# A change to a kernel

A Trainium2 kernel in Tile. Each change is traced through the code before it is run; then its result is given, and at the end why.

## The inputs

From the reference program:

~~~python
D_MODEL = 1024
BATCH = 1
SEQ = 1024
DEPTH = 2
CTX_LEN = 256
GRID_W = 64
BLOCK = 128
WINDOW = 128
ROPE_BASE = 10000.0
NORM_EPS = 1e-6
NEG_INF = -1e30
F32 = jnp.float32
MIX_W = D_MODEL
RW_HEAD = 64
RW_W = MIX_W // 4
RW_HEADS = RW_W // RW_HEAD
RW_DECAY_LORA = 32
RW_ICLR_LORA = 32
RW_GATE_LORA = 64
RW_GN_EPS = 64e-5
DF_W = MIX_W // 4
DF_HEADS = 4
DF_V = DF_W // DF_HEADS
DF_QK = DF_V // 2
GQ_W = MIX_W - RW_W - DF_W
GQ_HEAD = 64
GQ_HEADS = GQ_W // GQ_HEAD
GQ_KV = 2
GQ_GROUP = GQ_HEADS // GQ_KV
D_FF = ((8 * D_MODEL // 3 + 127) // 128) * 128
IN_SIZES = (RW_W, RW_W, RW_W, RW_GATE_LORA, 2 * RW_DECAY_LORA, 2 * RW_ICLR_LORA,
            DF_HEADS * 2 * DF_QK, DF_HEADS * 2 * DF_QK, DF_W,
            GQ_HEADS * GQ_HEAD, GQ_KV * GQ_HEAD, GQ_KV * GQ_HEAD)
IN_W = sum(IN_SIZES)
kernel_name = 'hybrid_rwkv7_diffattn_swa_prefix_dit'
_first_inputs = setup_inputs
_narrow_inputs = setup_inputs
~~~

The reference program's inputs, by name, type and shape:

~~~text
x: float32 [1, 1024, 1024]
c: float32 [1, 1024]
ctx: float32 [1, 256, 1024]
c_ctx: float32 [1024]
ada_w: float32 [2, 1024, 6144]
ada_b: float32 [2, 6144]
norm_g: float32 [2, 4, 1024]
w_in: float32 [2, 1024, 2496]
w_out: float32 [2, 1024, 1024]
rw_conv: float32 [2, 3, 768]
rw_w0: float32 [2, 2, 256]
rw_w_up: float32 [2, 2, 32, 256]
rw_a0: float32 [2, 2, 256]
rw_a_up: float32 [2, 2, 32, 256]
rw_g_up: float32 [2, 64, 256]
rw_k_k: float32 [2, 256]
rw_k_a: float32 [2, 256]
rw_r_k: float32 [2, 4, 64]
rw_ln_g: float32 [2, 256]
rw_ln_b: float32 [2, 256]
df_lambda: float32 [2, 4, 32]
df_norm_g: float32 [2, 64]
gq_sink: float32 [2, 8]
ff_w_gate: float32 [2, 1024, 2816]
ff_w_up: float32 [2, 1024, 2816]
ff_w_down: float32 [2, 2816, 1024]
ff_conv_w: float32 [2, 3, 2816]
ff_conv_b: float32 [2, 2816]
~~~

## The kernel

This version passes the check below. Parts that the changes do not touch are left out, as marked.

~~~python
import math
from contextlib import ExitStack
import numpy as np
import concourse.bass as bass
import concourse.tile as tile
from concourse import mybir
from concourse._compat import with_exitstack
F32 = mybir.dt.float32
F32R = mybir.dt.float32r
BF16 = mybir.dt.bfloat16
I32 = mybir.dt.int32
AF = mybir.ActivationFunctionType
ALU = mybir.AluOpType
AX = mybir.AxisListType
PSUM = bass.MemoryType.PSUM
DRAM = bass.MemoryType.DRAM
D = 1024
T = 1280
NT = 10
NCTX = 2
KD = 8
DFF = 2816
NF = DFF // 128
NEPS = 1e-6
GEPS = 64e-5
CDEC = -0.5 * math.exp(-0.5)
# ... lines 27 to 32 stand in the diff
    out["k_ident"] = np.eye(128, dtype=f)
    s = np.arange(64)
    strict = (s[:, None] < s[None, :]).astype(f)
    incl = (s[:, None] <= s[None, :]).astype(f)
# ... lines 37 to 56 left out
    sg = np.ones((128, 1), f)
# ... lines 58 to 65 left out
    for nm, dim in (("df", 32), ("gq", 64)):
# ... lines 67 to 76 left out
class K:
    def __init__(self, ctx, tc, a, out, stop=None):
# ... lines 79 to 82 left out
        self.dp = ec(tc.tile_pool(name="dram", bufs=1, space=DRAM))
        self.sp = ec(tc.tile_pool(name="small", bufs=1))
        self.uid = 0
        self.banks = {None: ("b", 8)}
    def nm(self, p):
        self.uid += 1
        return f"{p}{self.uid}"
    def al(self, tag, shape, bufs=1, dt=F32, n=None):
        return self.mp.tile(shape, dt, tag=tag, bufs=bufs, name=self.nm(n or tag))
    def sm(self, shape, tag, bufs=2, dt=F32):
        return self.sp.tile(shape, dt, tag=tag, bufs=bufs, name=self.nm(tag))
    def bk(self, n, tag=None):
        tag, bufs = self.banks[tag or n] if (tag or n) in self.banks else self.banks[None]
# ... lines 96 to 103 stand in the diff
        h = self.sm([128, 40], "nh", 4)[:p, :n]
        it = self.sm([128, 40], "ni", 4, I32)[:p, :n]
        t = self.sm([128, 40], "nt", 4)[:p, :n]
        v.tensor_scalar(out=t, in0=ss, scalar1=scale, scalar2=eps, op0=ALU.mult, op1=op1)
        v.tensor_scalar(out=it, in0=t.bitcast(I32), scalar1=1, scalar2=None, op0=ALU.arith_shift_right)
        v.tensor_scalar(out=y.bitcast(I32), in0=it, scalar1=-1.0, scalar2=float(0x5F3759DF), op0=ALU.mult, op1=ALU.add)
        v.tensor_scalar(out=h, in0=t, scalar1=-0.5, scalar2=None, op0=ALU.mult)
        for _ in range(3):
            v.tensor_tensor(out=t, in0=y, in1=y, op=ALU.mult)
            v.tensor_tensor(out=t, in0=t, in1=h, op=ALU.mult)
            v.scalar_tensor_tensor(out=y, in0=t, scalar=1.5, in1=y, op0=ALU.add, op1=ALU.mult)
# ... lines 115 to 124 left out
    def mm3(self, out, lh, ll, rh, rl, first, last):
        mm = self.nc.tensor.matmul
        mm(out, lh, rh, start=first, stop=False)
        mm(out, lh, rl, start=False, stop=False)
        mm(out, ll, rh, start=False, stop=last)
    def consts(self):
# ... lines 131 to 133 left out
        self.scr_mod = [self.dram([2, 6144], f"scr_mod{l}") for l in range(DEPTH)]
        self.scr_raw = self.dram([6, 128, T], "scr_raw")
        self.scr_wa = self.dram([128, T], "scr_wa")
        self.scr_sg = self.dram([64, T], "scr_sg")
# ... lines 138 to 145 stand in the diff
        self.load(r[8:16], a["c_ctx"].rearrange("(k p) -> k p", p=128))
        nc.scalar.activation(t, r, AF.Tanh, scale=0.5)
        nc.vector.tensor_scalar(out=t, in0=t, scalar1=1.0, scalar2=0.5, op0=ALU.add, op1=ALU.mult)
        nc.vector.tensor_tensor(out=t, in0=t, in1=r, op=ALU.mult)
        ps = self.bk("c")
# ... lines 151 to 179 left out
        ps = self.bk("modT")
# ... lines 181 to 199 left out
        ps = self.bk("par")
# ... lines 201 to 211 left out
        self.gmask = c("gmask", [128, 2, 128])
# ... lines 213 to 230 left out
        self.band3 = c("band3", [128, 384], F32R)
# ... lines 232 to 234 left out
        self.identr = c("identr", [128, 128], F32R)
        nc.vector.tensor_copy(self.identr, self.ident)
        self.dng = c("dng", [128, 64])
        self.load(self.dng, a["df_norm_g"][l].partition_broadcast(128))
        self.sink = c("sink", [128, 8])
        self.load(self.sink, a["gq_sink"][l].partition_broadcast(128))
        self.nsink = c("nsink", [128, 8])
# ... lines 242 to 252 left out
        self.nlam = ls[:, 3:4]
# ... lines 254 to 264 left out
        ss = self.sm([128, 4], "nss", 2)
        rs = self.sm([128, 4], "nrs", 2)
# ... lines 267 to 306 left out
    def fm_proj(self, W, o, m, evac, c0=0):
        for t0, n in (((0, 320), (320, 320)) if c0 == 0 else ((c0, 640 - c0),)):
# ... lines 309 to 314 left out
    def rw_proj(self, W, o, j, g, c0=0):
# ... lines 316 to 320 left out
    def rw_lora(self, W, o_gd, o_wd, g, c0=0):
# ... lines 322 to 336 left out
        ps = self.bk("tm")
# ... lines 338 to 345 left out
        pv = ps.rearrange("p (g d) -> p g d", g=g)
        t1 = self.al("ra", [128, 512], 2)
# ... lines 348 to 357 left out
    def attn_proj(self, l, g):
        nc = self.nc
        last = l == DEPTH - 1
        for base, cols in ((0, [(960, 512)]), (512, [(1472, 256), (2240, 256)]), (1024, [(1728, 512)])):
            W = self.wchunk(l, cols)
# ... lines 363 to 378 left out
    def inproj(self, l, src, A, SH):
        last = l == DEPTH - 1
# ... lines 381 to 384 left out
        for g in range(2):
            self.load_hT(src, g, A, SH)
            c0 = 256 if last and g == 0 else 0
            self.attn_proj(l, g)
            W = self.wchunk(l, [(512, 448)])
# ... lines 390 to 392 left out
            W = self.wchunk(l, [(0, 512)])
            for j, cc in ((0, c0), (2, 0), (1, c0), (3, 0)):
                self.rw_proj(W, j * 128, j, g, cc)
    def rw_conv(self, ct, pr, v, last):
# ... lines 397 to 400 left out
        lo, hi = (a if pr < 2 else a - 1), (a + 256 if pr in (0, 4) else a + 257)
        if pr < 2:
            nc.gpsimd.memset(raw[:, :, 0:1], 0.0)
        if pr in (0, 4):
# ... lines 405 to 408 left out
        for i in range(3):
            o = v[:, a:a + 256] if i == 2 else self.al("rk", [128, 256], 4)
            res.append(o)
            if i < j0:
                nc.gpsimd.memset(o, 0.0)
                continue
            w = [self.pt[:, 6 * t + 2 * i + ct:6 * t + 2 * i + ct + 1] for t in range(3)]
            nc.scalar.activation(o, raw[:, i, 1:257], AF.Copy, scale=w[1])
# ... lines 417 to 437 stand in the diff
            wa = self.al("wa", [128, 256], 2)
            self.load(wa, self.scr_wa[:, sl])
            sq = tm1([128, 256], "sq")
            act.activation(sq, k, AF.Square, scale=kkw)
            pk = self.bk("kn")
            for i in range(2):
                mm(pk[:, 2 * i:2 * i + 2], sq[:, i * 128:i * 128 + 128], self.cols[:, 0:2], start=True, stop=True)
            rs = self.sm([128, 4], "kkrs", 2)
# ... lines 446 to 453 left out
            pw = self.bk("wl")
# ... lines 455 to 466 left out
            for d in range(2):
                mm(pa[:, d * 256:d * 256 + 256], self.lora[64:128, d * 256 + ct * 128:d * 256 + ct * 128 + 128], wa[64:128],
                   start=True, stop=True)
                act.activation(ta[:, d], pa[:, d * 256:d * 256 + 256], AF.Tanh, scale=0.5,
                               bias=ph[:, 2 * d + ct:2 * d + ct + 1])
# ... lines 472 to 477 left out
            bs = tm1([128, 256], "bs")
            gp.tensor_tensor(out=bs, in0=kd[:, 0], in1=kd[:, 1], op=ALU.add)
            vv.scalar_tensor_tensor(out=bs, in0=bs, scalar=rkw, in1=r, op0=ALU.mult, op1=ALU.mult)
            bon = self.bk("bon")
            for i in range(2):
                mm(bon[:, 2 * i:2 * i + 2], bs[:, i * 128:i * 128 + 128], self.cols[:, 0:2], start=True, stop=True)
            vv.tensor_copy(st["bon"][:, 4 * pr:4 * pr + 4], bon[:, :4])
            for d in range(2):
                pc = self.bk("cum")
                pcv = pc.rearrange("p (b i t) -> p b i t", b=2, i=2)
                for i in range(2):
                    mm(pcv[:, :, i], thh[:, i, d], self.tri[:, d].rearrange("p (b t) -> p b t", b=2), start=True, stop=False)
                    mm(pcv[:, :, i], thl[:, i, d], self.tri[:, d].rearrange("p (b t) -> p b t", b=2), start=False, stop=True)
                ea = tmp([128, 512], "ea")
# ... lines 492 to 499 stand in the diff
                    gp.tensor_copy(wc[:, 0, 4 * pr:4 * pr + 4], ea[:, 63:256:64])
                else:
                    f = lambda ap: ap[:, ::-1].rearrange("p (c t) -> p c t", c=4)
                    fq = lambda ap: ap.rearrange("p (c t) -> p c t", c=4)[:, ::-1, :]
                    gp.tensor_copy(wc[:, 1, 16 - 4 * pr:20 - 4 * pr], ea[:, 0:256:64][:, ::-1])
                gp.tensor_tensor(out=pq[:, :, 0:64], in0=f(kk), in1=f(ea[:, 256:512]), op=ALU.mult)
                gp.tensor_tensor(out=pq[:, :, 64:128], in0=fq(r), in1=fq(ea[:, 0:256]), op=ALU.mult)
                vv.tensor_tensor(out=kb[:, :, 0:64], in0=f(kd[:, d]), in1=f(eb), op=ALU.mult)
# ... lines 508 to 567 stand in the diff
            for u in range(4):
# ... lines 569 to 585 stand in the diff
            cs = [self.chunk(d, s) for d in range(2)]
            vr = self.al("vr", [128, 64], 2)
            x = 64 * (19 - cs[1])
            nc.gpsimd.tensor_copy(vr, st["v"][:, x:x + 64][:, ::-1])
            for d in range(2):
                nc.tensor.transpose(pb[:, d * 128:d * 128 + 128], st["kb"][d][cs[d] // 4][:, cs[d] % 4], self.ident)
# ... lines 592 to 595 left out
            R = st["R"]
# ... lines 597 to 610 left out
            po = self.bk("ro")
            if s < 19:
# ... lines 613 to 616 left out
                for d in range(2):
                    for h in range(2):
                        hp = slice(64 * h, 64 * h + 64)
# ... lines 620 to 624 left out
                        else:
# ... lines 626 to 628 left out
                            vv.scalar_tensor_tensor(out=o, in0=x, scalar=w, in1=rw, op0=ALU.mult, op1=ALU.add)
                st["R"] = Rn
            if last and s < 4:
                continue
            for d in range(2):
                c = cs[d]
                nat = c if d == 0 else 19 - c
                q = slice(64 * (nat % 2), 64 * (nat % 2) + 64)
# ... lines 637 to 643 stand in the diff
                if nat in st["done"]:
                    vv.tensor_tensor(out=dst, in0=src, in1=dst, op=ALU.add)
                else:
                    act.activation(dst, src, AF.Copy)
                    st["done"].add(nat)
    def rw_readout(self, st, groups):
        nc = self.nc
        vv, gp, act, mm = nc.vector, nc.gpsimd, nc.scalar, nc.tensor.matmul
# ... lines 652 to 665 stand in the diff
            vv.tensor_reduce(out=m, in_=o4, axis=AX.X, op=ALU.add)
            vv.tensor_scalar(out=m, in0=m, scalar1=1.0 / 64, scalar2=None, op0=ALU.mult)
            bc = lambda ap: ap.unsqueeze(2).broadcast_to([128, 2 * n, 64])
            xm = tmp([128, 2 * n, 64], "xm")
            gp.tensor_tensor(out=xm, in0=o4, in1=bc(m), op=ALU.subtract)
            sq = tmp([128, 2 * n, 64], "gsq")
            act.activation(sq, xm, AF.Square)
            vs = self.al("gv", [128, 8], 2)[:, :2 * n]
            vv.tensor_reduce(out=vs, in_=sq, axis=AX.X, op=ALU.add)
            rs = self.al("grs", [128, 8], 2)[:, :2 * n]
# ... lines 676 to 680 left out
            pv = self.bk("vt")
# ... lines 682 to 693 left out
    def raw64(self, c0, t0, n, scale=None):
        r = self.al("q", [128, 4, 64], self.QB)[:, :n]
        self.load(r, self.scr_qkv[t0 * 128:(t0 + n) * 128, c0:c0 + 64].rearrange("(t p) d -> p t d", p=128))
        if scale is not None:
            self.nc.gpsimd.tensor_scalar(out=r, in0=r, scalar1=scale, scalar2=None, op0=ALU.mult)
        return r
    def load_v(self, c0):
        nc = self.nc
        vh = self.al("vh", [128, NT, 2, 64], self.VB, F32R)
        for t0, n in self.tgroups(False):
            v = self.raw64(c0, t0, n)
# ... lines 705 to 712 stand in the diff
        nc = self.nc
        ps = self.bk("stk")
        for t in range(n):
            nc.tensor.transpose(ps[:, t * 128:t * 128 + 128], x[:, t].bitcast(F32), self.ident)
        self.nc.scalar.activation(dst, ps[:, :n * 128], AF.Copy)
    def df_stack(self, dst, raw, n, hi, lo):
        nc = self.nc
        rm = raw.unsqueeze(2).broadcast_to([128, n, 2, 32])
        x = self.al("q4", [128, 4, 4, 32], self.Q4B, F32R)[:, :n]
        nc.scalar.activation(x[:, :, hi], rm, AF.Copy)
        nc.gpsimd.tensor_tensor(out=x[:, :, lo], in0=rm, in1=x[:, :, hi], op=ALU.subtract)
        self.flip(dst, x.rearrange("p t a b -> p t (a b)"), n)
    def pv(self, o, P, kts, vh):
        nc = self.nc
        n = len(kts)
        po = self.bk("pv")[:, 0:256]
        for j0 in range(0, n, 2):
            m = min(2, n - j0)
            hi, lo = self.al("pt", [128, 512], self.PTB, F32R, "pth"), self.al("pt", [128, 512], self.PTB, F32R, "ptl")
            ps = self.bk("pT")
            for j in range(m):
                for u in range(2):
                    c = (2 * j + u) * 128
                    nc.tensor.transpose(ps[:, c:c + 128], P(u, j0 + j), self.ident)
            w = m * 256
            nc.scalar.activation(hi[:, :w], ps[:, :w], AF.Copy)
            nc.vector.tensor_tensor(out=lo[:, :w], in0=ps[:, :w], in1=hi[:, :w], op=ALU.subtract)
            for j in range(m):
                c = slice(j * 256, j * 256 + 256)
                v = vh[:, kts[j0 + j]]
                first, last = j0 + j == 0, j0 + j == n - 1
                if first:
                    nc.tensor.matmul(po, v.rearrange("p a d -> p (a d)"), hi[:, c], start=True, stop=False)
                nc.tensor.matmul(po[0:64], v[:, 0], lo[:, c], start=False, stop=False)
                if not first:
                    nc.tensor.matmul(po, v.rearrange("p a d -> p (a d)"), hi[:, c], start=False, stop=last)
        nc.scalar.activation(o, po, AF.Copy)
    def unflip(self, o, n):
        nc = self.nc
        ps = self.bk("yT")
# ... lines 753 to 890 stand in the diff
            j = self.al("pj", [128, 512], 1, BF16)
            nc.scalar.activation(j, y[h], AF.Square, accum_out=ss[:, h:h + 1])
        nc.vector.tensor_tensor(out=ss[:, 2:3], in0=ss[:, 0:1], in1=ss[:, 1:2], op=ALU.add)
        self.rsqrt(rs, ss[:, 2:3], 1.0 / D, NEPS, 1)
        for h in range(2):
            c = slice(h * 512, h * 512 + 512)
            t = self.al("po", [128, 512], 2)
            nc.vector.scalar_tensor_tensor(out=t, in0=y[h], scalar=rs, in1=gate[:, c], op0=ALU.mult, op1=ALU.mult)
            nc.gpsimd.tensor_tensor(out=x[:, c], in0=x[:, c], in1=t, op=ALU.add)
        self.load(out, x)
    def outproj(self, l, src, dst):
        nc = self.nc
        last = l == DEPTH - 1
        W = [[], []]
        for h in range(2):
            for k in range(KD):
                r = self.al("wr", [128, 512], 3)
                self.load(r, self.a["w_out"][l, k * 128:(k + 1) * 128, h * 512:h * 512 + 512])
                hi = self.al("w", [128, 512], 32, F32R, "oh")
                lo = self.al("w", [128, 512], 32, F32R, "ol")
# ... lines 911 to 949 left out
    def ffn(self, l, src, A, SH, dst):
        nc, a = self.nc, self.a
        vv, act, gp, mm = nc.vector, nc.scalar, nc.gpsimd, nc.tensor.matmul
        last = l == DEPTH - 1
        nm = self.nm
# ... lines 955 to 961 left out
        for W, tiles, halo, zeros in self.ffn_layout(l):
# ... lines 963 to 1036 left out
            for i, (t, c) in enumerate(tiles):
                x = ft([128, D], "x", 3)
                self.load(x, self.xsrc(src, t))
                ss, rs = self.sm([128, 4], "oss", 3), self.sm([128, 1], "ors", 3)
# ... lines 1041 to 1049 left out
    def phase(self, name, banks, psum=True):
        es = ExitStack()
        self.banks = banks
        self.pp = es.enter_context(self.tc.tile_pool(name="ps" + name, bufs=1, space=PSUM, reuse_waits="tile"))
        self.mp = es.enter_context(self.tc.tile_pool(name="sb" + name, bufs=1, reuse_waits="tile"))
        return es
    def run(self):
        for l in range(DEPTH):
            self.l, last = l, l == DEPTH - 1
            src, mid, dst = 2 * l - 1, 2 * l, 2 * l + 1
            with self.phase(f"in{l}", {None: ("b", 8)}):
# ... lines 1061 to 1063 left out
                    self.ada(0, range(4))
                self.params(l)
                A, SH = self.modT(l, 0)
                self.inproj(l, src, A, SH)
# ... lines 1068 to 1094 stand in the diff
            with self.phase(f"ff{l}", {None: ("b", 4)}):
                self.xb = 3
                self.ffn(l, mid, *A2, dst)
ARGS = ["x", "c", "ctx", "c_ctx", "ada_w", "ada_b", "norm_g", "w_in", "w_out", "rw_conv", "rw_w0", "rw_w_up",
        "rw_a0", "rw_a_up", "rw_g_up", "rw_k_k", "rw_k_a", "rw_r_k", "rw_ln_g", "rw_ln_b", "df_lambda",
# ... lines 1100 to 1105 left out
def kernel(**inputs):
# ... lines 1107 to 1113 left out
    for name in ARGS + CONSTS:
        arr = np.ascontiguousarray(np.asarray(inputs[name] if name in ARGS else hc[name]))
        arrays[f"in_{name}_dram"] = arr
        args.append(nc.dram_tensor(f"in_{name}_dram", arr.shape, _mybir.dt.from_np(arr.dtype), kind="ExternalInput").ap())
    args.append(nc.dram_tensor("out_0_dram", (1, 1024, 1024), F32, kind="ExternalOutput").ap())
# ... lines 1119 to 1122 left out
~~~

## The check

Each version is built for the chip and then run in the instruction-level simulator with its race detector on. The run must end, and the outputs must be finite and agree with the reference within bounds. A version can fail by a data race, a semaphore race, a deadlock, NaN or inf, wrong values, a read of memory that it has not written, or a refusal by the build. The simulator fills memory that was never written with NaN and refuses most reads of bytes that still belong to an earlier tile. Tile gives a tile its slot at its first write; tiles of one tag take their slots in the order in which the code first writes them, while other ready work may be reordered; a deadlock over slots is found when the kernel is built.

## Change 1, to the kernel above

~~~diff
--- before.py
+++ after.py
@@ -27,6 +27,7 @@
 NEG = -1e30
 SEGS = ((0, 256), (256, 1024))
 DEPTH = 2
+DF_HEADS = 4
 def host_consts():
     f = np.float32
     out = {}
@@ -96,8 +97,11 @@
         return self.pp.tile([128, 512], F32, tag=tag, bufs=bufs, name=self.nm(n))
     def dram(self, shape, n):
         return self.dp.tile(shape, F32, name=n, tag=n)
-    def load(self, out, in_):
-        self.nc.sync.dma_start(out=out, in_=in_)
+    def load(self, out, in_, after=None):
+        i = self.nc.sync.dma_start(out=out, in_=in_)
+        if after is not None:
+            self.tc.add_manual_dep(i.ins, after.ins.name, mybir.DependencyInfo(
+                mybir.DependencyClass.Sync, mybir.DependencyReason.DATA), reason="late load")
     def rsqrt(self, y, ss, scale, eps, n, op1=ALU.add):
         v = self.nc.vector
         p = ss.shape[0]
@@ -138,8 +142,8 @@
         self.scr_qkv = self.dram([T, 1536], "scr_qkv")
         self.scr_y = self.dram([T, D], "scr_y")
         self.scr_x = [self.dram([T, D], f"scr_x{i}") for i in range(2 * DEPTH - 1)]
-        self.scr_n = self.dram([2, 2, 80 * 1024], "scr_n")
-        self.scr_i = self.dram([2, 2, 2, 80 * 1024], "scr_i")
+        self.scr_n = self.dram([2, 2, 96 * 1024], "scr_n")
+        self.scr_i = self.dram([2, 2, 2, 96 * 1024], "scr_i")
         r = self.cp.tile([16, 128], F32, name="c_rows", tag="c_rows")
         t = self.cp.tile([16, 128], F32, name="c_t", tag="c_t")
         self.load(r[0:8], a["c"].rearrange("o (k p) -> (o k) p", p=128))
@@ -417,21 +421,23 @@
             for t in (0, 2):
                 nc.vector.scalar_tensor_tensor(out=o, in0=raw[:, i, t:t + 256], scalar=w[t], in1=o, op0=ALU.mult, op1=ALU.add)
         return res[0], res[1]
-    def rw_prep(self, ct, last):
-        nc = self.nc
+    def rw_begin(self, ct):
+        st = dict(ct=ct, v=self.al("rv", [128, T], 2), pq=[[None] * 5 for _ in range(2)], kb=[[None] * 5 for _ in range(2)],
+                  R=None, O=None, done=set())
+        st["wc"] = self.sm([128, 2, 20], "wc", 2)
+        st["bon"] = self.sm([128, 20], "bonus", 2)
+        return st
+    def rw_prep(self, st, prs, last):
+        nc = self.nc
+        ct, v, wc = st["ct"], st["v"], st["wc"]
         vv, gp, act, mm = nc.vector, nc.gpsimd, nc.scalar, nc.tensor.matmul
         pt, ph = self.pt, self.ph
         kkw, rkw = pt[:, 22 + ct:23 + ct], pt[:, 26 + ct:27 + ct]
         tmp = lambda sh, n, dt=F32: self.al("rt", sh, 5, dt, n)
         tm1 = lambda sh, n, dt=F32: self.al("r1", sh, 4, dt, n)
-        v = self.al("rv", [128, T], 2)
-        st = dict(ct=ct, v=v, pq=[[None] * 5 for _ in range(2)], kb=[[None] * 5 for _ in range(2)])
-        wc = self.sm([128, 2, 20], "wc", 2)
-        st["wc"] = wc
-        st["bon"] = self.sm([128, 20], "bonus", 2)
         w0c = self.w0b.rearrange("p (d c) -> p d c", d=2)[:, :, ct * 128:ct * 128 + 128]
         w2c = self.lora[0:64].rearrange("p (d c) -> p d c", d=2)[:, :, ct * 128:ct * 128 + 128]
-        for pr in (0, 4, 1, 3, 2):
+        for pr in prs:
             c0 = pr * 256
             sl = slice(c0, c0 + 256)
             r, k = self.rw_conv(ct, pr, v, last)
@@ -492,8 +498,8 @@
                 act.activation(ea, pc, AF.Exp, scale=CDEC)
                 eb = tm1([128, 256], "eb")
                 act.activation(eb, pc[:, 0:256], AF.Exp, scale=-CDEC)
-                pq = self.al("pk", [128, 4, 128], 20, n="pq")
-                kb = self.al("pk", [128, 4, 128], 20, n="kb")
+                pq = self.al("pk", [128, 4, 128], self.PKB, n="pq")
+                kb = self.al("pk", [128, 4, 128], self.PKB, n="kb")
                 if d == 0:
                     f = lambda ap: ap.rearrange("p (c t) -> p c t", c=4)
                     fq = f
@@ -508,60 +514,59 @@
                 vv.tensor_tensor(out=kb[:, :, 64:128], in0=f(ta[:, d]), in1=f(eb), op=ALU.mult)
                 pi = pr if d == 0 else 4 - pr
                 st["pq"][d][pi], st["kb"][d][pi] = pq, kb
-        return st
     @staticmethod
     def chunk(d, s):
         return s if d == 0 else (16 + s if s < 4 else s - 4)
     def rw_gram(self, st, g):
         nc = self.nc
         ct, mm, vv = st["ct"], nc.tensor.matmul, nc.vector
+        s0, ns = self.STEPS[g]
         nv = self.scr_n[ct, g].rearrange("(s u b i j) -> s b i u j", u=4, b=2, i=32, j=32)
-        G = [self.al("G", [128, 4, 128], self.GB) for _ in range(10)]
-        for sp in range(0, 10, 2):
-            pss = [self.bk("gram") for _ in range(2)]
+        G = [self.al("G", [128, 4, 128], self.GB) for _ in range(ns)]
+        for sp in range(0, ns, 2):
+            for h in range(2):
+                ps = self.bk("gram")
+                hp = slice(64 * h, 64 * h + 64)
+                for i in range(2):
+                    for d in range(2):
+                        c = self.chunk(d, s0 + sp + i)
+                        x = (2 * i + d) * 128
+                        mm(ps[:, x:x + 128], st["kb"][d][c // 4][hp, c % 4], st["pq"][d][c // 4][hp, c % 4], start=True, stop=True)
+                for i in range(2):
+                    vv.tensor_tensor(out=G[sp + i][:, h:4:2], in0=ps[:, 256 * i:256 * i + 256].rearrange("p (d c) -> p d c", d=2),
+                                     in1=self.gmask, op=ALU.mult)
             for i in range(2):
-                s = 10 * g + sp + i
-                for d in range(2):
-                    c = self.chunk(d, s)
-                    for h in range(2):
-                        hp = slice(64 * h, 64 * h + 64)
-                        x = (2 * i + d) * 128
-                        mm(pss[h][:, x:x + 128], st["kb"][d][c // 4][hp, c % 4], st["pq"][d][c // 4][hp, c % 4],
-                           start=True, stop=True)
-            for i in range(2):
-                for h in range(2):
-                    vv.tensor_tensor(out=G[sp + i][:, h:4:2], in0=pss[h][:, 256 * i:256 * i + 256].rearrange("p (d c) -> p d c", d=2),
-                                     in1=self.gmask, op=ALU.mult)
                 for b in range(2):
                     self.load(nv[sp + i, b], G[sp + i][64 + 32 * b:96 + 32 * b, :, 32 * b:32 * b + 32])
-        N = self.al("N", [80, 32, 32])
-        self.load(N, self.scr_n[ct, g].rearrange("(p i j) -> p i j", i=32, j=32))
-        Y = self.al("Y", [80, 32, 32])
+        n = ns * 8
+        N = self.al("N", [96, 32, 32])[:n]
+        self.load(N, self.scr_n[ct, g, :n * 1024].rearrange("(p i j) -> p i j", i=32, j=32))
+        Y = self.al("Y", [96, 32, 32])[:n]
         yf = Y.rearrange("p i j -> p (i j)")
         nc.gpsimd.memset(yf, 0.0)
         nc.gpsimd.memset(yf[:, 0:1024:33], 1.0)
-        tmp = self.al("invt", [80, 256])
+        tmp = self.al("invt", [96, 256])[:n]
         for j in range(31, 0, -1):
             w = 32 - j
             o = tmp[:, 0:j * w].rearrange("p (a b) -> p a b", b=w)
-            vv.tensor_tensor(out=o, in0=N[:, 0:j, j].unsqueeze(2).broadcast_to([80, j, w]),
-                             in1=Y[:, j, j:32].unsqueeze(1).broadcast_to([80, j, w]), op=ALU.mult)
+            vv.tensor_tensor(out=o, in0=N[:, 0:j, j].unsqueeze(2).broadcast_to([n, j, w]),
+                             in1=Y[:, j, j:32].unsqueeze(1).broadcast_to([n, j, w]), op=ALU.mult)
             vv.tensor_tensor(out=Y[:, 0:j, j:32], in0=Y[:, 0:j, j:32], in1=o, op=ALU.add)
-        si = self.scr_i[ct, g]
+        si = self.scr_i[ct, g, :, :n * 1024]
         self.load(si[0], yf)
         nc.scalar.activation(N, Y.rearrange("p i j -> p j i"), AF.Copy)
         self.load(si[1], N.rearrange("p i j -> p (i j)"))
         iv = si[0].rearrange("(s u b i j) -> s b i u j", u=4, b=2, i=32, j=32)
-        for sl in range(10):
+        for sl in range(ns):
             gt = G[sl]
-            if sl % 5 == 0:
-                XT = self.al("XT", [128, 20, 32])
+            if sl % 4 == 0:
+                XT = self.al("XT", [128, 16, 32])
                 m1s = XT[96:128].rearrange("p n j -> p (n j)")
-                self.load(XT[64:96], si[1].rearrange("(n b i j) -> b i n j", b=2, i=32, j=32)[0][:, 4 * sl:4 * sl + 20])
+                self.load(XT[64:96], si[1].rearrange("(n b i j) -> b i n j", b=2, i=32, j=32)[0][:, 4 * sl:4 * sl + 16])
             ps = self.bk("off")
-            m1 = m1s[:, sl % 5 * 128:sl % 5 * 128 + 128]
+            m1 = m1s[:, sl % 4 * 128:sl % 4 * 128 + 128]
             for u in range(4):
-                mm(ps[96:128, u * 32:u * 32 + 32], gt[64:96, u, 32:64], XT[64:96, sl % 5 * 4 + u], start=True, stop=True)
+                mm(ps[96:128, u * 32:u * 32 + 32], gt[64:96, u, 32:64], XT[64:96, sl % 4 * 4 + u], start=True, stop=True)
             nc.scalar.activation(m1, ps[96:128, 0:128], AF.Copy)
             for b in range(2):
                 self.load(gt[64 + 32 * b:96 + 32 * b, :, 32 * b:32 * b + 32], iv[sl, b])
@@ -569,17 +574,17 @@
                 mm(ps[64:96, 128 + u * 32:160 + u * 32], m1[:, u * 32:u * 32 + 32], gt[96:128, u, 32:64], start=True, stop=True)
             nc.scalar.activation(gt[64:96, :, 32:64], ps[64:96, 128:256].rearrange("p (u j) -> p u j", u=4), AF.Copy)
         return G
-    GB = 16
+    GB, PKB = 16, 24
+    STEPS = ((0, 8), (8, 12))
     def rw_scan(self, st, g, G, last):
         nc = self.nc
         mm, vv, act = nc.tensor.matmul, nc.vector, nc.scalar
         wc = st["wc"]
         if g == 0:
-            st["R"] = None
             st["O"] = self.al("O", [128, NT, 128])
-            st["done"] = set()
-        for sl in range(10):
-            s = 10 * g + sl
+        s0, ns = self.STEPS[g]
+        for sl in range(ns):
+            s = s0 + sl
             gt = G[sl]
             kv = self.al("kv", [128, 512], 2)
             pb = self.bk("kvt")
@@ -637,7 +642,7 @@
                 if R is not None:
                     mm(po[q, 256 + d * 128:384 + d * 128], st["pq"][d][c // 4][:, c % 4, 64:128], R[:, d], start=True, stop=False)
                 for u in (2 * d, 2 * d + 1):
-                    mm(po[q, 256 + u * 64:320 + u * 64], gt[:, u, 64:128], kv[:, 256 + u * 64:320 + u * 64],
+                    st["end"] = mm(po[q, 256 + u * 64:320 + u * 64], gt[:, u, 64:128], kv[:, 256 + u * 64:320 + u * 64],
                        start=R is None, stop=R is None or u % 2 == 1)
                 dst = st["O"][q, nat // 2]
                 src = po[q, 256 + d * 128:384 + d * 128]
@@ -652,14 +657,14 @@
         ct = st["ct"]
         cc = slice(ct * 128, ct * 128 + 128)
         ln = self.al("r1", [128, 2, 128], 4, n="ln")
-        self.load(ln[:, 0], self.a["rw_ln_g"][self.l, cc].partition_broadcast(128))
-        self.load(ln[:, 1], self.a["rw_ln_b"][self.l, cc].partition_broadcast(128))
+        self.load(ln[:, 0], self.a["rw_ln_g"][self.l, cc].partition_broadcast(128), st["end"])
+        self.load(ln[:, 1], self.a["rw_ln_b"][self.l, cc].partition_broadcast(128), st["end"])
         tmp = lambda sh, n, dt=F32: self.al("rt", sh, 5, dt, n)
         for tiles in groups:
             n = len(tiles)
             t0 = tiles[0]
             sg = tmp([64, n * 128], "sg")
-            self.load(sg, self.scr_sg[:, t0 * 128:(t0 + n) * 128])
+            self.load(sg, self.scr_sg[:, t0 * 128:(t0 + n) * 128], st["end"])
             o = st["O"][:, t0:t0 + n]
             o4 = o.rearrange("p t (h v) -> p (t h) v", h=2)
             m = self.al("gm", [128, 8], 2)[:, :2 * n]
@@ -705,8 +710,8 @@
             nc.scalar.activation(vh[:, t0:t0 + n, 0], v, AF.Copy)
             nc.gpsimd.tensor_tensor(out=vh[:, t0:t0 + n, 1], in0=v, in1=vh[:, t0:t0 + n, 0], op=ALU.subtract)
         return vh
-    VB, KSB, PB, PW, PTB, QSB, QB = 1, 3, 7, 8, 4, 3, 4
-    Q4B = 3
+    VB, KSB, PB, PW, PTB, QSB, QB = 1, 3, 8, (5, 3), 4, 3, 4
+    Q4B, OB = 2, 1
     def tgroups(self, last):
         return [(2, 4), (6, 4)] if last else [(0, 4), (4, 4), (8, 2)]
     def flip(self, dst, x, n):
@@ -753,138 +758,186 @@
         for i in range(n):
             nc.tensor.matmul(ps[:, i * 64:i * 64 + 64], o[:, i * 128:i * 128 + 128], self.fold, start=True, stop=True)
         return ps[:, :n * 64].rearrange("p (t d) -> p t d", t=n)
-    def df_head(self, l, hd):
+    @staticmethod
+    def pipeline(units):
+        units[0][0]()
+        for i, (_, scores, values) in enumerate(units):
+            scores()
+            if i + 1 < len(units):
+                units[i + 1][0]()
+            values()
+    def df_units(self, l):
         nc = self.nc
         vv, act, gp = nc.vector, nc.scalar, nc.gpsimd
         last = l == DEPTH - 1
-        KS = [self.al("ks", [128, T], self.KSB, F32R) for _ in range(2)]
-        for t0, n in self.tgroups(False):
-            kr = self.raw64(256 + hd * 64, t0, n)
-            for m in range(2):
-                self.df_stack(KS[m][:, t0 * 128:(t0 + n) * 128], kr[:, :, 32 * m:32 * m + 32], n, slice(0, 4, 2), slice(1, 4, 2))
-        vh = self.load_v(512 + hd * 64)
-        yb = self.al("yb", [128, NT, 64], 2)
-        for t0, nt in [(2, 4), (6, 4)] if last else [(0, 2), (2, 4), (6, 4)]:
-            QS = []
-            qr = self.raw64(hd * 64, t0, nt, 32 ** -0.5)
-            for m in range(2):
-                S = self.al("qs", [128, 512], self.QSB, F32R)
-                self.df_stack(S[:, :nt * 128], qr[:, :, 32 * m:32 * m + 32], nt, slice(0, 2), slice(2, 4))
-                QS.append(S)
-            po = self.al("osb", [128, 512], 1)
-            rL = self.al("drl", [128, 4], 2)
-            for i0 in range(0, nt, 2):
+        units = []
+        for hd in range(DF_HEADS):
+            hs = {}
+            def head(hd=hd, hs=hs):
+                hs["K"] = [self.al("ks", [128, T], self.KSB, F32R) for _ in range(2)]
+                for t0, n in self.tgroups(False):
+                    kr = self.raw64(256 + hd * 64, t0, n)
+                    for m in range(2):
+                        self.df_stack(hs["K"][m][:, t0 * 128:(t0 + n) * 128], kr[:, :, 32 * m:32 * m + 32], n, slice(0, 4, 2), slice(1, 4, 2))
+                hs["v"] = self.load_v(512 + hd * 64)
+                hs["y"] = self.al("yb", [128, NT, 64], 2)
+            def finish(hd=hd, hs=hs):
+                t0 = 2 if last else 0
+                n = NT - t0
+                y = hs["y"][:, t0:]
+                sq = self.al("ysq", [128, NT, 64], 1, n="dsq")
+                act.activation(sq[:, t0:], y, AF.Square)
+                ss, rs = self.al("dss", [128, NT], 2), self.al("drs", [128, NT], 2)
+                vv.tensor_reduce(out=ss[:, :n], in_=sq[:, t0:], axis=AX.X, op=ALU.add)
+                self.rsqrt(rs[:, :n], ss[:, :n], 1.0 / 64, NEPS, n)
+                gp.tensor_tensor(out=sq[:, t0:], in0=y, in1=rs[:, :n].unsqueeze(2).broadcast_to([128, n, 64]), op=ALU.mult)
+                gp.tensor_tensor(out=sq[:, t0:], in0=sq[:, t0:], in1=self.dng.unsqueeze(1).broadcast_to([128, n, 64]), op=ALU.mult)
+                self.load(self.scr_y[t0 * 128:, 256 + hd * 64:320 + hd * 64].rearrange("(t p) d -> p t d", p=128), sq[:, t0:])
+            groups = [(2, 4), (6, 4)] if last else [(0, 2), (2, 4), (6, 4)]
+            for t0, nt in groups:
+                gs = {}
                 nk = 2 if t0 < NCTX else NT
-                w = nk * 128
-                P2 = []
-                for i in (i0, i0 + 1):
-                    nm, L, cf = self.al("dnm", [128, 2], 4), self.al("dl", [128, 2], 4), self.al("dcf", [128, 4], 4)
-                    P = []
+                def group(t0=t0, nt=nt, hd=hd, gs=gs):
+                    qr = self.raw64(hd * 64, t0, nt, 32 ** -0.5)
+                    gs["Q"] = [self.al("qs", [128, 512], self.QSB, F32R) for _ in range(2)]
                     for m in range(2):
-                        s = self.pp.tile([128, 1536], F32, tag="s", bufs=2, name=self.nm("sc"))
-                        for c0 in range(0, w, 512):
-                            c1 = min(w, c0 + 512)
-                            nc.tensor.matmul(s[:, c0:c1], QS[m][:, i * 128:i * 128 + 128], KS[m][:, c0:c1], start=True, stop=True)
-                        vv.tensor_reduce(out=nm[:, m:m + 1], in_=s[:, :w], axis=AX.X, op=ALU.max, negate=True)
-                        p = self.al("pw", [128, T], self.PW)
-                        act.activation(p[:, :w], s[:, :w], AF.Exp, bias=nm[:, m:m + 1], accum_out=L[:, m:m + 1])
-                        P.append(p)
-                    vv.reciprocal(out=cf[:, 2:4], in_=L)
-                    vv.scalar_tensor_tensor(out=cf[:, 1:2], in0=cf[:, 3:4], scalar=L[:, 0:1], in1=self.nlam,
-                                            op0=ALU.mult, op1=ALU.mult)
-                    gp.tensor_copy(rL[:, i:i + 1], cf[:, 2:3])
-                    p0, p1 = P[0][:, :w], P[1][:, :w]
-                    act.activation(p1, p1, AF.Copy, scale=cf[:, 1:2])
-                    gp.tensor_tensor(out=p0, in0=p0, in1=p1, op=ALU.add)
-                    P2.append(p0)
-                self.pv(po[:, i0 * 128:i0 * 128 + 256], lambda u, j: P2[u][:, j * 128:j * 128 + 128], list(range(nk)), vh)
-            o = self.unflip(po, nt)
-            vv.tensor_tensor(out=yb[:, t0:t0 + nt], in0=o, in1=rL[:, :nt].unsqueeze(2).broadcast_to([128, nt, 64]), op=ALU.mult)
-        t0 = 2 if last else 0
-        n = NT - t0
-        y = yb[:, t0:]
-        sq = self.al("yb", [128, NT, 64], 2, n="dsq")
-        act.activation(sq[:, t0:], y, AF.Square)
-        ss, rs = self.al("dss", [128, NT], 2), self.al("drs", [128, NT], 2)
-        vv.tensor_reduce(out=ss[:, :n], in_=sq[:, t0:], axis=AX.X, op=ALU.add)
-        self.rsqrt(rs[:, :n], ss[:, :n], 1.0 / 64, NEPS, n)
-        gp.tensor_tensor(out=sq[:, t0:], in0=y, in1=rs[:, :n].unsqueeze(2).broadcast_to([128, n, 64]), op=ALU.mult)
-        gp.tensor_tensor(out=sq[:, t0:], in0=sq[:, t0:], in1=self.dng.unsqueeze(1).broadcast_to([128, n, 64]), op=ALU.mult)
-        self.load(self.scr_y[t0 * 128:, 256 + hd * 64:320 + hd * 64].rearrange("(t p) d -> p t d", p=128), sq[:, t0:])
-    def gq_group(self, l, g):
+                        self.df_stack(gs["Q"][m][:, :nt * 128], qr[:, :, 32 * m:32 * m + 32], nt, slice(0, 2), slice(2, 4))
+                    gs["o"] = self.al("osb", [128, 512], self.OB)
+                    gs["r"] = self.al("drl", [128, 4], 3)
+                for i0 in range(0, nt, 2):
+                    us = {}
+                    def prepare(i0=i0, first=t0 == groups[0][0], head=head, group=group):
+                        if i0 == 0:
+                            if first:
+                                head()
+                            group()
+                    def scores(i0=i0, nk=nk, us=us, gs=gs, hs=hs):
+                        us["P"] = [self.df_scores(gs["Q"], hs["K"], gs["r"], i, nk) for i in (i0, i0 + 1)]
+                    def values(i0=i0, t0=t0, nt=nt, nk=nk, us=us, gs=gs, hs=hs, finish=finish, end=t0 == groups[-1][0]):
+                        P = us["P"]
+                        o = gs["o"]
+                        self.pv(o[:, i0 * 128:i0 * 128 + 256], lambda u, j: P[u][:, j * 128:j * 128 + 128], list(range(nk)), hs["v"])
+                        if i0 + 2 == nt:
+                            vv.tensor_tensor(out=hs["y"][:, t0:t0 + nt], in0=self.unflip(o, nt),
+                                             in1=gs["r"][:, :nt].unsqueeze(2).broadcast_to([128, nt, 64]), op=ALU.mult)
+                            if end:
+                                finish()
+                    units.append((prepare, scores, values))
+        return units
+    def df_scores(self, QS, KS, rL, i, nk):
+        nc = self.nc
+        vv, act, gp = nc.vector, nc.scalar, nc.gpsimd
+        w = nk * 128
+        nm, L, cf = self.al("dnm", [128, 2], 4), self.al("dl", [128, 2], 4), self.al("dcf", [128, 4], 4)
+        P = []
+        for m in range(2):
+            s = self.pp.tile([128, 1536], F32, tag="s", bufs=2, name=self.nm("sc"))
+            for c0 in range(0, w, 512):
+                c1 = min(w, c0 + 512)
+                nc.tensor.matmul(s[:, c0:c1], QS[m][:, i * 128:i * 128 + 128], KS[m][:, c0:c1], start=True, stop=True)
+            vv.tensor_reduce(out=nm[:, m:m + 1], in_=s[:, :w], axis=AX.X, op=ALU.max, negate=True)
+            p = self.al("p1w" if m else "p0w", [128, T], self.PW[m])
+            act.activation(p[:, :w], s[:, :w], AF.Exp, bias=nm[:, m:m + 1], accum_out=L[:, m:m + 1])
+            P.append(p)
+        vv.reciprocal(out=cf[:, 2:4], in_=L)
+        vv.scalar_tensor_tensor(out=cf[:, 1:2], in0=cf[:, 3:4], scalar=L[:, 0:1], in1=self.nlam, op0=ALU.mult, op1=ALU.mult)
+        gp.tensor_copy(rL[:, i:i + 1], cf[:, 2:3])
+        p0, p1 = P[0][:, :w], P[1][:, :w]
+        act.activation(p1, p1, AF.Copy, scale=cf[:, 1:2])
+        gp.tensor_tensor(out=p0, in0=p0, in1=p1, op=ALU.add)
+        return p0
+    def gq_units(self, l):
         nc = self.nc
         vv, act, gp, mm = nc.vector, nc.scalar, nc.gpsimd, nc.tensor.matmul
-        last = l == DEPTH - 1
-        KH, KL = self.al("ks", [128, T], self.KSB, F32R), self.al("ks", [128, T], self.KSB, F32R)
-        for t0, n in self.tgroups(False):
-            rm = self.raw64(768 + g * 64, t0, n).unsqueeze(2).broadcast_to([128, n, 2, 64])
-            h = self.al("q4", [128, 4, 2, 64], self.Q4B, F32R)[:, :n]
-            act.activation(h, rm, AF.Copy)
-            self.flip(KH[:, t0 * 128:(t0 + n) * 128], h.rearrange("p t a b -> p t (a b)"), n)
-            x = self.al("q4", [128, 4, 2, 64], self.Q4B, F32R)[:, :n]
-            gp.tensor_tensor(out=x, in0=rm, in1=h, op=ALU.subtract)
-            self.flip(KL[:, t0 * 128:(t0 + n) * 128], x.rearrange("p t a b -> p t (a b)"), n)
-        vh = self.load_v(896 + g * 64)
-        sink, nsink = self.sink[:, 4 * g:4 * g + 4], self.nsink[:, 4 * g:4 * g + 4]
-        for qt in range(2 if last else 0, NT):
-            qr = self.al("q", [128, 4, 64], self.QB)
-            self.load(qr.rearrange("p h d -> p (h d)"), self.scr_qkv[qt * 128:qt * 128 + 128, 1024 + 256 * g:1280 + 256 * g])
-            gp.tensor_scalar(out=qr, in0=qr, scalar1=0.125, scalar2=None, op0=ALU.mult)
-            x = self.al("q4", [128, 4, 2, 64], self.Q4B, F32R)
-            act.activation(x[:, :, 0], qr, AF.Copy)
-            gp.tensor_tensor(out=x[:, :, 1], in0=qr, in1=x[:, :, 0], op=ALU.subtract)
-            QS = self.al("qs", [128, 512], self.QSB, F32R)
-            self.flip(QS, x.rearrange("p t a b -> p t (a b)"), 4)
-            lo, hi = (max(qt - 1, 2), min(qt + 1, NT - 1)) if qt >= NCTX else (0, -1)
-            wl = (hi - lo + 1) * 128
-            bs = self.band3[:, (lo - qt + 1) * 128:(lo - qt + 1) * 128 + wl]
-            M, L = self.al("gm_", [128, 4], 2), self.al("gl_", [128, 4, 4], 2)
-            if not wl:
-                gp.memset(L[:, :, 1], 0.0)
-            po = self.al("osb", [128, 512], 1)
-            for h0 in (0, 2):
-                m2 = self.al("gmx", [128, 2, 2], 4)
-                sx = self.bk("sc")
-                sl = []
-                for u in range(2):
-                    q = QS[:, (h0 + u) * 128:(h0 + u) * 128 + 128]
-                    o = sx[:, u * 256:u * 256 + 256]
-                    mm(o, q, KH[:, 0:256], start=True, stop=False)
-                    mm(o, q, KL[:, 0:256], start=False, stop=True)
-                    if wl:
-                        s = self.bk("sc")
-                        mm(s[:, :wl], self.identr, bs, start=True, stop=False)
-                        mm(s[:, :wl], q, KH[:, lo * 128:lo * 128 + wl], start=False, stop=False)
-                        mm(s[:, :wl], q, KL[:, lo * 128:lo * 128 + wl], start=False, stop=True)
-                        vv.tensor_reduce(out=m2[:, 1, u:u + 1], in_=s[:, :wl], axis=AX.X, op=ALU.max, negate=True)
-                        sl.append(s)
-                vv.tensor_reduce(out=m2[:, 0], in_=sx.rearrange("p (u k) -> p u k", u=2), axis=AX.X, op=ALU.max, negate=True)
-                Mh = M[:, h0:h0 + 2]
-                vv.tensor_tensor(out=Mh, in0=m2[:, 0], in1=nsink[:, h0:h0 + 2], op=ALU.min)
-                if wl:
-                    vv.tensor_tensor(out=Mh, in0=Mh, in1=m2[:, 1], op=ALU.min)
-                px = self.al("p", [128, 512], self.PB)
-                pl = []
-                for u in range(2):
-                    b = M[:, h0 + u:h0 + u + 1]
-                    act.activation(px[:, u * 256:u * 256 + 256], sx[:, u * 256:u * 256 + 256], AF.Exp, bias=b,
-                                   accum_out=L[:, h0 + u, 0:1])
-                    if wl:
-                        p = self.al("p", [128, 512], self.PB)
-                        act.activation(p[:, :wl], sl[u][:, :wl], AF.Exp, bias=b, accum_out=L[:, h0 + u, 1:2])
-                        pl.append(p)
-                def tile_of(u, j):
-                    if j < 2:
-                        return px[:, u * 256 + j * 128:u * 256 + j * 128 + 128]
-                    return pl[u][:, (j - 2) * 128:(j - 1) * 128]
-                self.pv(po[:, h0 * 128:h0 * 128 + 256], tile_of, [0, 1] + list(range(lo, hi + 1)), vh)
-            vv.tensor_tensor(out=M, in0=M, in1=sink, op=ALU.add)
-            act.activation(L[:, :, 2], M, AF.Exp)
-            vv.tensor_reduce(out=L[:, :, 3], in_=L[:, :, 0:3], axis=AX.X, op=ALU.add)
-            vv.reciprocal(out=L[:, :, 3], in_=L[:, :, 3])
-            y = self.al("gy", [128, 4, 64], 1)
-            vv.tensor_tensor(out=y, in0=self.unflip(po, 4), in1=L[:, :, 3:4].broadcast_to([128, 4, 64]), op=ALU.mult)
-            self.load(self.scr_y[qt * 128:qt * 128 + 128, 512 + g * 256:768 + g * 256], y.rearrange("p h d -> p (h d)"))
+        t1 = 2 if l == DEPTH - 1 else 0
+        units = []
+        for g in range(2):
+            hs = {}
+            def head(g=g, hs=hs):
+                hs["K"] = KH, KL = [self.al("ks", [128, T], self.KSB, F32R) for _ in range(2)]
+                for t0, n in self.tgroups(False):
+                    rm = self.raw64(768 + g * 64, t0, n).unsqueeze(2).broadcast_to([128, n, 2, 64])
+                    h = self.al("q4", [128, 4, 2, 64], self.Q4B, F32R)[:, :n]
+                    act.activation(h, rm, AF.Copy)
+                    self.flip(KH[:, t0 * 128:(t0 + n) * 128], h.rearrange("p t a b -> p t (a b)"), n)
+                    x = self.al("q4", [128, 4, 2, 64], self.Q4B, F32R)[:, :n]
+                    gp.tensor_tensor(out=x, in0=rm, in1=h, op=ALU.subtract)
+                    self.flip(KL[:, t0 * 128:(t0 + n) * 128], x.rearrange("p t a b -> p t (a b)"), n)
+                hs["v"] = self.load_v(896 + g * 64)
+            for qt in range(t1, NT):
+                qs = {}
+                lo, hi = (max(qt - 1, 2), min(qt + 1, NT - 1)) if qt >= NCTX else (0, -1)
+                def query(g=g, qt=qt, qs=qs):
+                    qr = self.al("q", [128, 4, 64], self.QB)
+                    self.load(qr.rearrange("p h d -> p (h d)"), self.scr_qkv[qt * 128:qt * 128 + 128, 1024 + 256 * g:1280 + 256 * g])
+                    gp.tensor_scalar(out=qr, in0=qr, scalar1=0.125, scalar2=None, op0=ALU.mult)
+                    x = self.al("q4", [128, 4, 2, 64], self.Q4B, F32R)
+                    act.activation(x[:, :, 0], qr, AF.Copy)
+                    gp.tensor_tensor(out=x[:, :, 1], in0=qr, in1=x[:, :, 0], op=ALU.subtract)
+                    qs["Q"] = self.al("qs", [128, 512], self.QSB, F32R)
+                    self.flip(qs["Q"], x.rearrange("p t a b -> p t (a b)"), 4)
+                    qs["M"], qs["L"] = self.al("gm_", [128, 4], 3), self.al("gl_", [128, 4, 4], 3)
+                    if hi < lo:
+                        gp.memset(qs["L"][:, :, 1], 0.0)
+                    qs["o"] = self.al("osb", [128, 512], self.OB)
+                for h0 in (0, 2):
+                    us = {}
+                    def prepare(qt=qt, h0=h0, head=head, query=query):
+                        if h0 == 0:
+                            if qt == t1:
+                                head()
+                            query()
+                    def scores(g=g, qt=qt, h0=h0, lo=lo, hi=hi, us=us, qs=qs, hs=hs):
+                        us["P"] = [self.gq_scores(g, h, qt, lo, hi, qs, hs) for h in (h0, h0 + 1)]
+                    def values(g=g, qt=qt, h0=h0, lo=lo, hi=hi, us=us, qs=qs, hs=hs):
+                        P = us["P"]
+                        o = qs["o"]
+                        self.pv(o[:, h0 * 128:h0 * 128 + 256], lambda u, j: P[u][j // 3][:, j % 3 * 128:j % 3 * 128 + 128],
+                                [0, 1] + list(range(lo, hi + 1)), hs["v"])
+                        if h0:
+                            M, L = qs["M"], qs["L"]
+                            vv.tensor_tensor(out=M, in0=M, in1=self.sink[:, 4 * g:4 * g + 4], op=ALU.add)
+                            act.activation(L[:, :, 2], M, AF.Exp)
+                            vv.tensor_reduce(out=L[:, :, 3], in_=L[:, :, 0:3], axis=AX.X, op=ALU.add)
+                            vv.reciprocal(out=L[:, :, 3], in_=L[:, :, 3])
+                            y = self.al("gy", [128, 4, 64], 1)
+                            vv.tensor_tensor(out=y, in0=self.unflip(o, 4), in1=L[:, :, 3:4].broadcast_to([128, 4, 64]), op=ALU.mult)
+                            self.load(self.scr_y[qt * 128:qt * 128 + 128, 512 + g * 256:768 + g * 256], y.rearrange("p h d -> p (h d)"))
+                    units.append((prepare, scores, values))
+        return units
+    def gq_scores(self, g, h, qt, lo, hi, qs, hs):
+        nc = self.nc
+        vv, act, mm = nc.vector, nc.scalar, nc.tensor.matmul
+        KH, KL = hs["K"]
+        q = qs["Q"][:, h * 128:h * 128 + 128]
+        M, L = qs["M"], qs["L"]
+        m2 = self.al("gmx", [128, 2], 4)
+        cts = [[0, 1, lo], list(range(lo + 1, hi + 1))] if hi >= lo else [[0, 1]]
+        sc = []
+        for c, kt in enumerate(cts):
+            w = len(kt) * 128
+            s = self.bk("sc")
+            for x, k0, n in ([(0, 0, 256), (256, lo * 128, 128)][:len(kt) - 1] if c == 0 else [(0, kt[0] * 128, w)]):
+                o = s[:, x:x + n]
+                b = (k0 // 128 - qt + 1) * 128
+                mask = k0 >= 256 and k0 // 128 + n // 128 - 1 != qt
+                if mask:
+                    mm(o, self.identr, self.band3[:, b:b + n], start=True, stop=False)
+                mm(o, q, KH[:, k0:k0 + n], start=not mask, stop=False)
+                mm(o, q, KL[:, k0:k0 + n], start=False, stop=True)
+            vv.tensor_reduce(out=m2[:, c:c + 1], in_=s[:, :w], axis=AX.X, op=ALU.max, negate=True)
+            sc.append(s)
+        b = M[:, h:h + 1]
+        vv.tensor_tensor(out=b, in0=m2[:, 0:1], in1=self.nsink[:, 4 * g + h:4 * g + h + 1], op=ALU.min)
+        if len(cts) > 1:
+            vv.tensor_tensor(out=b, in0=b, in1=m2[:, 1:2], op=ALU.min)
+        P = []
+        for c, kt in enumerate(cts):
+            w = len(kt) * 128
+            p = self.al("p", [128, 384], self.PB)
+            act.activation(p[:, :w], sc[c][:, :w], AF.Exp, bias=b, accum_out=L[:, h, c:c + 1])
+            P.append(p)
+        return P
     def post(self, y, ss, rs, gate, x, out):
         nc = self.nc
         for h in range(2):
@@ -1068,27 +1121,32 @@
                 if l == 0:
                     self.ada(0, range(4, 12))
                     self.ada(1, range(12))
-            banks = {None: ("r", 3)}
-            for n in ("sc", "stk", "pT", "yT"):
-                banks[n] = ("a", 4)
-            banks["pv"] = ("o", 1)
+            banks = {None: ("r", 1), "kvt": ("k", 1), "y": ("y", 2), "ro": ("y", 2), "sc": ("s", 2), "pT": ("t", 1)}
+            for n in ("stk", "pv", "yT"):
+                banks[n] = ("o", 1)
+            groups = ([0, 1], [2, 3, 4, 5], [6, 7, 8, 9])[1 if last else 0:]
             with self.phase(f"mx{l}", banks):
                 self.rw_consts(l)
-                self.KSB, self.VB, self.QSB, self.PTB, self.QB = 2, 1, 3, 4, 4
+                self.KSB, self.VB, self.QSB, self.PTB, self.QB, self.OB = 2, 1, 2, 4, 4, 1
                 self.at_consts(l)
+                st = [None, None]
                 for ct in range(2):
-                    st = self.rw_prep(ct, last)
-                    for g in range(2):
-                        G = self.rw_gram(st, g)
-                        self.rw_scan(st, g, G, last)
-                    self.rw_readout(st, ([0, 1], [2, 3, 4, 5], [6, 7, 8, 9])[1 if last else 0:])
-                for g in range(2):
-                    self.gq_group(l, g)
-            with self.phase(f"df{l}", {None: ("a", 2), "sc": ("s", 2), "pv": ("a", 2)}):
-                self.KSB, self.VB, self.QSB, self.PTB, self.QB = 4, 2, 6, 6, 8
+                    st[ct] = self.rw_begin(ct)
+                    self.rw_prep(st[ct], (0, 4, 1), last)
+                    G = self.rw_gram(st[ct], 0)
+                    if ct:
+                        with self.tc.issue_after(st[0]["end"].ins):
+                            self.rw_readout(st[0], groups)
+                    self.rw_scan(st[ct], 0, G, last)
+                    self.rw_prep(st[ct], (3, 2), last)
+                    self.rw_scan(st[ct], 1, self.rw_gram(st[ct], 1), last)
+                with self.tc.issue_after(st[1]["end"].ins):
+                    self.rw_readout(st[1], groups)
+                self.pipeline(self.gq_units(l))
+            with self.phase(f"df{l}", {None: ("o", 1), "pT": ("t", 1)}):
+                self.KSB, self.VB, self.QSB, self.PTB, self.QB, self.OB = 4, 2, 6, 6, 8, 2
                 self.at_consts(l)
-                for h in range(4):
-                    self.df_head(l, h)
+                self.pipeline(self.df_units(l))
             with self.phase(f"op{l}", {None: ("b", 8)}):
                 A2 = self.modT(l, 1)
                 self.outproj(l, src, mid)
~~~

### Trace

1. Hunks in order.
 - `DF_HEADS = 4` becomes a global.
 - `load` gains `after`, a manual Sync edge.
 - `scr_n`, `scr_i` grow from 80 to 96 rows of 1024.
 - `rw_begin` is split from `rw_prep`, which now takes `prs`.
 - Tag `pk` goes from 20 to `PKB` = 24 slots.
 - `rw_gram` runs `STEPS` of 8 and 12, with one "gram" bank at a time and `XT` of 16 columns.
 - `rw_scan` uses `STEPS` and records `st["end"]`.
 - `rw_readout` loads wait on `st["end"]`.
 - `PB`, `PW`, `Q4B`, `OB` change.
 - `df_head` and `gq_group` become lists of (prepare, scores, values) closures run by `pipeline`. The `gq` scores move to two banks of at most 384 columns, and the masks are applied selectively.
 - `run` has new bank maps and a new order.

2. PSUM totals. Phase mx: r1+k1+y2+s2+t1+o1 = 8 banks. Phase df: tag "s" is 1536 fp32 = 3 banks, times 2 = 6, plus o and t = 8. Both fit exactly.

3. Do three preps feed the first eight steps? Steps 0..7 use d=0 chunks 0..7 (pi 0, 1) and d=1 chunks 16..19 and 0..3 (pi 4, 0). With `pi = pr if d == 0 else 4 - pr`, those are pr 0, 1 and pr 0, 4. `(0, 4, 1)` covers them. Steps 8..19 need pi 2, 3, 4 and 1, 2, 3, 4, all present after `(3, 2)`. A tensor half needs at most 20 `pk` tiles, and 24 slots exist. The line reading `wc` in the scan is left out.

4. Gram sizes. g=0: n = 64 rows, `scr_n[ct, g, :65536]`, written by s = 0..7 at 8192 elements each. g=1: n = 96, s = 0..11, 98304 elements, the whole buffer. `XT` reloads at sl = 0, 4, 8; the last takes `[:, 32:48]` of 48. `m1s` is 512 wide and its last slice is 384:512. `tmp` needs at most 16*16 = 256 columns. G: 8 then 12 tiles in 16 slots, with the scan of the first 8 coded before the 12 are written. All within bounds.

5. Does one "r" bank suffice for gram? Each `ps` is filled by four matmuls and read by two `tensor_tensor` before the next `bk("gram")` is written. The same order holds for "bon" and "cum". Several lines of `rw_prep` and `rw_readout` are left out, so their bank lifetimes are not visible.

6. Readout order. `O` has one slot. `rw_readout(st[0])` is coded before `rw_scan(st[1], 0)`, whose first write takes the slot. `rv`, `wc` and `bonus` have two slots each. The edges to `st[0]["end"]` point at an instruction coded earlier, which itself waits for nothing in the readout, so they close no cycle.

7. Masks in `gq_scores`. qt=2: lo=2, hi=3; tile 2 equals qt, no mask; tile 3 takes `b` = 256, band columns 256:384. qt=5: tile 4 takes band 0:128; tiles 5, 6 take 128:384. qt=9: tile 8 takes band 0:128; tile 9 has no mask. The centre block spans distances below the window of 128, so leaving it out agrees with the window. In `s`, the group on columns 0:256 is finished before `start=True` on 256:384 clears the bank's bits, so no open sum is lost; the Trainium skill's PSUM page states that clearing touches bits and not data. `P[u][j // 3]` with `j % 3` maps 0, 1, lo to the first tile and the rest to the second.

8. `VB` = 1 in mx: does the pipeline lock? `head` of g=1 runs in prepare, before `values` of the last g=0 unit, which still reads the old `vh`. The first write of the new `vh` must wait for those reads. Held meanwhile: three `q` tiles from `load_v`; the query's `q` takes the fourth of `QB` = 4. `values` needs "o", "t", `pt`, `osb` and `gy`, none of which is behind the new `vh`. The stalled write can be passed by ready work, so no cycle appears. `KSB` = 2 is fine because the last g=0 scores are coded before the new keys.

9. `osb` with `OB` = 1: the next tile is only named in prepare; its first write is in its own `values`, after `unflip` of the previous one. No overlap.

10. Closure variables, one at a time. In `df_units`, `prepare`, `scores`, `values`, `group`, `head` and `finish` bind every loop value they use as defaults. In `gq_units`, `scores` and `values` bind `lo=lo, hi=hi`. `query` is declared `def query(g=g, qt=qt, qs=qs)`, yet its body tests `if hi < lo:`. Which `hi` and `lo` does it see? They are free variables of `gq_units`, looked up at the call. `self.pipeline(self.gq_units(l))` builds the whole list first, so every call sees the values of the last trip: g=1, qt=9, lo = 8, hi = 9. The test 9 < 8 is false on every call.

11. Consequence in layer 0. `t1` = 0, so units exist for qt = 0 and 1, where the bound lo, hi are (0, -1). The skipped line is `gp.memset(qs["L"][:, :, 1], 0.0)`. In `gq_scores`, `cts` is `[[0, 1]]`, so only c=0 runs and `accum_out=L[:, h, 0:1]` writes column 0 for each head. `values` writes column 2 by `act.activation(L[:, :, 2], M, AF.Exp)`. Then `vv.tensor_reduce(out=L[:, :, 3], in_=L[:, :, 0:3], ...)` reads column 1, which nobody has written in this `gl_` tile. The old code tested `if not wl:` inline, with current values, so the write existed.

12. Can another line supply column 1? `gl_` is a fresh tile per query. qt = 0 and 1 of g=0 take their slots before any windowed query has used the tag. Those bytes are either never written or left by a tile of an earlier pool such as the in-phase one. For g=1 they would hold an older `gl_` tile. Neither is a legal read. The first such read is in `values` of qt=0, h0=2, which every schedule must execute.

13. Ranking. The unwritten read of step 11 is certain on every schedule. The one-bank lifetimes in left-out lines and the `vh` stall of step 8 are only possibilities, and nothing printed turns them into a cycle. If the simulator let the read through, NaN fill or stale sums would follow in the softmax denominator, but the read itself is met first. The forecast is a failure at the `tensor_reduce` over `L[:, :, 0:3]` for context query tiles in layer 0, as a read of memory this tile never wrote.

Verdict before the run: it reads memory that it has not written, or goes out of bounds (chance of passing: 4 in 100).

### Result

The version read memory that it had not written, or went out of bounds.

~~~text
RuntimeError: Attempt to read data for sbuf tensor gl_1794_8130 (id: 1393) accessed memory that's potentially conflicting with
  - qkv501_2408 (line 92, id: 426)
~~~

## Trying a fix

Steps 10 to 12 found this. The message names `gl_1794_8130`, a tile of tag `gl_`, whose read meets bytes of the older tile `qkv501_2408`: column 1 of `L`, never written for a context query. `query` must bind its own `lo` and `hi`; no other printed closure there lacks them.

~~~diff
--- before.py
+++ after.py
@@ -868,5 +868,5 @@
                 qs = {}
                 lo, hi = (max(qt - 1, 2), min(qt + 1, NT - 1)) if qt >= NCTX else (0, -1)
-                def query(g=g, qt=qt, qs=qs):
+                def query(g=g, qt=qt, lo=lo, hi=hi, qs=qs):
                     qr = self.al("q", [128, 4, 64], self.QB)
                     self.load(qr.rearrange("p h d -> p (h d)"), self.scr_qkv[qt * 128:qt * 128 + 128, 1024 + 256 * g:1280 + 256 * g])
~~~

With `lo` and `hi` bound at definition, qt = 0 and 1 test -1 < 0 and the memset writes column 1 before the reduce reads columns 0 to 2. Windowed queries keep skipping it and fill column 1 through `accum_out`. No tile or slot is added. The remaining risk is a fault that the early stop hid: the df phase, its closures and the second layer have not been seen to run, though building already ended without a deadlock. Chance of passing: 88 in 100.

The patched version passed the check.

The run confirms that the context queries no longer meet unwritten bytes, and that no second fault stopped the df phase or the second layer; the patched version was not run on a chip. The patch cures the fault: it restores an initialising write and gives up no overlap and no part of the change. The one-line hunk was the only edit, so this run tested it alone.

## Why change 1 failed

A Python closure looks up a free name when it is called, while a default is fixed when the `def` runs; and the check refuses most reads of bytes that are unwritten or still belong to an earlier tile. Before the change, `if not wl:` ran inline in the loop, with the values of its own trip. A chip would be harmed by the code of the failing version: leftover bytes would enter the softmax denominator of those queries (not run).

The trace in hindsight. The forecast was right. Step 10 decided it by asking which `hi` and `lo` the closure sees; steps 11 and 12 followed the missing memset to the reduce. Step 3 has one false count: steps 8..19 "need pi 2, 3, 4 and 1, 2, 3, 4". For d=1, `s - 4` gives chunks 4..15, so pi 1, 2, 3; pi 4 serves steps 0..3. Coverage still holds. Step 10 calls `hi` and `lo` free variables of `gq_units`; they are local to `gq_units` and free in `query`, and its conclusion stands. Step 12 left open "never written or left by a tile of an earlier pool"; the message shows an earlier tile. The patched version keeps one "r" bank and `VB` = 1, so the doubts of steps 5 and 8 caused no failure in that run. Step 5 rested partly on left-out lines, as did step 7 for the contents of `band3`.

To carry over. When inline loop code is turned into closures that run after their own trip of the loop, check every loop variable in each body against its defaults, including names used only in a condition that guards an initialising write.
